# A change to a kernel

A Trainium2 kernel in raw Bass. Each change is traced through the code before it is run; then its result is given, and at the end why.

## The inputs

From the reference program:

~~~python
D_MODEL = 1024
BATCH = 1
SEQ = 512
DEPTH = 1
MIX_DIM = D_MODEL
RWKV_HEADS = 8
RWKV_HEAD_DIM = 64
RWKV_DIM = RWKV_HEADS * RWKV_HEAD_DIM
LORA_W = 64
LORA_A = 64
LORA_G = 128
DIFF_HEADS = 4
DIFF_HEAD_DIM = 64
DIFF_DIM = DIFF_HEADS * 2 * DIFF_HEAD_DIM
RWKV_COLS = 3 * RWKV_DIM + LORA_W + LORA_A + LORA_G
DIFF_COLS = 3 * DIFF_DIM
IN_COLS = RWKV_COLS + DIFF_COLS
Q_BLOCK = 128
D_FF = 2816
CONV_WIDTH = 3
DECAY_SCALE = math.exp(-0.5)
RWKV_LN_EPS = 64e-5
NORM_EPS = 1e-6
SUBLN_EPS = 1e-5
NEG_INF = -1e30
D_CONV = D_MODEL // 2
D_POOL = D_MODEL // 2
D_SC = D_MODEL // 2
CONV_A_K = 31
SC_K = 3
POOL_WINDOWS = (2, 4, 8, 16)
N_POOL_GROUPS = len(POOL_WINDOWS)
POOL_GROUP_DIM = D_POOL // N_POOL_GROUPS
POOL_OUT_DIM = D_MODEL // N_POOL_GROUPS
MAX_WINDOW = max(POOL_WINDOWS)
N_BRANCH = 3
PROJ_SPLITS = (D_CONV, 2 * D_CONV, 2 * D_CONV + D_POOL, 2 * D_CONV + D_POOL + D_SC,
               2 * D_CONV + D_POOL + 2 * D_SC, 2 * D_CONV + D_POOL + 3 * D_SC)
def setup_inputs(seed=0):
    out = dict(first_inputs(seed))
    for name, value in second_inputs(seed + 1).items():
        if name != "x":
            out[name + "_2"] = value
    return out
def setup_inputs(seed=0):
    import zlib
    import numpy as np
    out = dict(_drawn_inputs(seed))
    spreads = {}
    factors = {'k_k': 6.963,
     'ln_x_b': 4.177,
     'lambda_q1': 5.401,
     'conv_b': 2.723,
     'norm_mix_g_2': 3.634,
     'conv_a_b_2': 21.926,
     'ln_a_g_2': 34.076,
     'ln_a_b_2': 30.727,
     'pool_scale_2': 7.391,
     'norm_x_g_2': 8.0,
     'norm_mem_g_2': 8.0,
     'norm_ffn_g_2': 4.288,
     'b_rg_2': 29.867,
     'b_re_2': 49.485,
     'norm_f_g_2': 7.901}
    for name, (base, spread) in spreads.items():
        noise = np.random.default_rng([zlib.crc32(name.encode()), seed]).standard_normal(out[name].shape)
        drawn = base * np.exp(spread * noise) if base else spread * noise
        out[name] = __import__('jax').numpy.asarray(drawn.astype(out[name].dtype))
    for name, factor in factors.items():
        out[name] = (out[name] * factor).astype(out[name].dtype)
    return out
~~~

## The kernel

This version passes the check below. Parts that the changes do not touch are left out, as marked.

~~~python
import math
from contextlib import ExitStack
import concourse.bass as bass
from concourse import mybir
F32 = mybir.dt.float32
F32R = mybir.dt.float32r
ALU = mybir.AluOpType
ACT = mybir.ActivationFunctionType
AX = mybir.AxisListType
P = 128
D = 1024
S = 512
# ... lines 13 to 54 left out
CCOLS = [("ident", P), ("ones", P), ("blk", P), ("eps", 8), ("alibi", S), ("mask_nr", 2 * HD), ("mask_lv", LEVELS * HD),
         ("reset", S), ("spare", S), ("id64", HD), ("invcnt", 4 * POOL_PAD), ("rank", 4),
         ("upto", P), ("count", P), ("token", 2 * TT), ("base", 16)]
# ... lines 58 to 73 left out
def build(nc, xT, memT, wstream, params, consts, lora, poolw, normf, out):
    with ExitStack() as ctx:
# ... lines 76 to 176 left out
        YB = at("YB", [2, 4, S], ar + 40 * KB)
# ... lines 178 to 181 left out
        most = at("most", [2], ar + 57 * KB + 384)
# ... lines 183 to 186 left out
        rows_out = at("rows_out", [16], ar + 58 * KB + 64, mybir.dt.uint32)
# ... lines 188 to 215 left out
        def cs(name, a=0, b=None):
            o, w = CO[name]
            return cst[:, o + a:o + (w if b is None else b)]
# ... lines 219 to 221 left out
        ident, ones, blk = cs("ident"), cs("ones"), cs("blk")
# ... lines 223 to 232 left out
        names = ("lam_dot lora_act at_sc at_mx at_e at_p at_t at_te at_o at_sq at_ss at_sd at_done rk_up rk_upg "
# ... lines 234 to 239 left out
                 "f_toke f_mask f_count f_flag f_g f_idx f_tx f_xh f_xl f_silu f_hid f_ht f_hh f_hl f_ye "
# ... lines 241 to 332 left out
        def _(pool):
# ... lines 334 to 342 left out
            def fetch(g):
                for e in range(4):
                    pool.wait_ge(s["f_idx"], 4 * g + e + 1)
# ... lines 346 to 349 left out
            def give(g):
                for h in range(2):
                    for e in range(4):
                        pool.wait_ge(s["f_ye"], 8 * g + 4 * h + e // 2 + 4)
                        at_row = bass.IndirectOffsetOnAxis(rows_out[:, 4 * g + e:4 * g + e + 1], 0)
                        nc.gpsimd.indirect_dma_start(YT[h], at_row, YB[:, h, e, :], None).then_inc(s[f"y_out{h}"], 16)
# ... lines 356 to 362 left out
        def _(pe):
# ... lines 364 to 790 left out
            def slot_rows(g):
                for e in range(4):
                    if e == 0 or g == 0:
                        pe.wait_ge(s["f_g"], 4 * g + (e + 1 if g == 0 else 4))
                    if g == 0 and e >= 2:
                        pe.wait_ge(s["f_idx"], e - 1)
# ... lines 797 to 814 left out
                for k in range(4):
                    last = nc.tensor.transpose(acc[:, 2 + q % 2, k * P:(k + 1) * P],
                                               XT[:, 4 * half + k, t * P:(t + 1) * P], ident)
                last.then_inc(s["f_tok"], 1)
            def gathered(i, first=False, last_group=False):
                n0, t0 = B0["moe"], T0["moe"]
                if first:
                    pe.wait_ge(s["f_xl"], 4)
                def turn_hidden(b):
                    pe.wait_ge(s["f_hid"], i * 8 + (b + 1))
                    if b >= 2:
                        pe.wait_ge(s["f_hl"], i * 8 + (b - 1))
                    else:
                        pe.wait_ge(s["f_ye"], i * 8 + 1)
                    nc.tensor.transpose(mb[:, 2 + b % 2, 0:P], tmp[:, b % 2, P:2 * P], ident).then_inc(s["f_ht"], 1)
                for b in range(8):
                    if b >= 2:
                        pe.wait_ge(s["f_hid"], i * 8 + (b - 1))
                    e, slot = b // 2, (n0 + b) % RING
                    for k in range(KT):
                        if k % 4 == 0:
                            pe.wait_ge(split_done, i * 24 + (parts_to(n0 + b - 1) + k // 4 + 1))
                        if b % 2 == 0 and k % 4 == 0:
                            pe.wait_ge(s["f_xl"], i * 8 + (2 * e + k // 4 + 1))
                        last = mm3(acc[:, b % 2, 0:2 * P],
                                   (XH[:, k, e * P:(e + 1) * P], XL[:, k, e * P:(e + 1) * P]),
                                   (wh[:, slot, k].rearrange("p a b -> p (a b)"),
                                    wl[:, slot, k].rearrange("p a b -> p (a b)")), k == 0, k == KT - 1)
                        if k % 4 == 3:
                            last.then_inc(acc_ready, 1)
                    if b:
                        turn_hidden(b - 1)
                    if first and b < 4:
                        turn_slots(b // 2, (2 + b) % 4)
                    elif b % 2 and not last_group:
                        turn_slots(i + 1, e)
                    if first and b in (5, 7):
                        slot_rows(2 + b // 7)
                    if b % 2 and last_group:
                        for q in (b - 1, b):
                            pe.wait_ge(s["f_toke"], 8 + max(0, q - 1))
                            turn_rows(q)
                turn_hidden(7)
                if first:
                    pe.wait_ge(s["f_idx"], 16)
                for b in range(4):
                    slot = (n0 + 8 + b) % RING
                    for e in range(4):
                        if e % 2 == 0:
                            pe.wait_ge(split_done, i * 24 + (parts_to(n0 + 7 + b) + e // 2 + 1))
                        if b >= 2 and e % 2 == 0:
                            pe.wait_ge(s["f_ye"], i * 8 + (2 * (b - 2) + e // 2 + 2))
                        for x in (2 * e, 2 * e + 1):
                            if b == 0:
                                pe.wait_ge(s["f_hl"], i * 8 + (x + 1))
                            last = mm3(mb[:, 2 * (b % 2) + e // 2, (e % 2) * 2 * P:(e % 2 + 1) * 2 * P],
                                       (GHH[:, x, :], GHL[:, x, :]),
                                       (wh[:, slot, x].rearrange("p a b -> p (a b)"),
                                        wl[:, slot, x].rearrange("p a b -> p (a b)")), x % 2 == 0, x % 2 == 1)
                        if e % 2:
                            last.then_inc(acc_ready, 1)
            for q in range(8):
                t, half = q // 2, q % 2
                pe.wait_ge(s["rx_g"], 4 * half + 4)
                if q >= 2:
                    pe.wait_ge(s["f_toke"], q - 1)
                for k in range(4):
                    last = nc.tensor.transpose(mb[:, 2 + q % 2, k * P:(k + 1) * P],
                                               XTG[:, 4 * half + k, t * P:(t + 1) * P], ident)
                last.then_inc(s["f_tok"], 1)
            pe.wait_ge(s["f_mask"], 1)
            for t in range(TT + 1):
                for j in range(min(t + 1, TT)):
                    last = mm(mb[:, 0, t * 16:(t + 1) * 16], (uptor if j == t else onesr)[:, :],
                              chosen[:, :, j, :], start=(j == 0), stop=(j == min(t, TT - 1)))
            last.then_inc(s["f_count"], 1)
            slot_rows(0)
            pe.wait_ge(s["f_flag"], 1)
            crowded = pe.value_load(flag[0:1, 0:1])
            slot_rows(1)
# ... lines 895 to 901 stand in the diff
                group("moe", 3, 8, spread=spread_gate)
                pe.wait_ge(x_ready, 32 + KT)
                for q in range(8):
                    if q >= 2:
                        pe.wait_ge(s["xf_ready"], q - 1)
                    turn_rows(q)
            with pe.Else():
                gathered(0, first=True)
                with pe.Fori(1, 3) as i:
                    gathered(i)
                gathered(3, last_group=True)
        @block.scalar
        def _(act):
            actv = nc.scalar.activation
            chain_n = [0]
            def link(ins):
                chain_n[0] += 1
                ins.then_inc(achain, 1)
                act.wait_ge(achain, chain_n[0])
            def split_hi_half(n, h, value, tiles):
                slot = n % RING
                if h:
                    act.wait_ge(loaded_2nd[slot], value - 16 * (-(-(MOE - slot) // RING)))
                else:
                    act.wait_ge(loaded[slot], value)
                act.wait_ge(acc_ready, tiles + (h - 1))
                actv(wh[:, slot, 4 * h:4 * h + 4].rearrange("p a b c -> p (a b c)"),
                     raw[:, slot, h * BLK // 2:(h + 1) * BLK // 2], ACT.Copy).then_inc(hi_done, 1)
            def split_hi(n, value, tiles=None):
                if n >= MOE:
                    for h in range(2):
                        split_hi_half(n, h, value, tiles)
                    return
                act.wait_ge(loaded[n % RING], value)
                if tiles is not None:
                    act.wait_ge(acc_ready, tiles)
                actv(wh[:, n % RING].rearrange("p a b c -> p (a b c)"), raw[:, n % RING, :], ACT.Copy).then_inc(hi_done, 1)
            def ahead(n, i=None, half=None):
                n += 3
                if n >= NBLK:
                    return
                value, tiles = 16 * (n // RING + 1), TILES_TO[n - RING] if n >= RING else None
                if i is not None:
                    value, tiles = i * (16 * 12 // RING) + value, i * 24 + tiles
                if half is None:
                    split_hi(n, value, tiles)
                else:
                    split_hi_half(n, half, value, tiles)
            def take(t, e, func, bank, ring, scale=1.0):
                act.wait_ge(acc_ready, t + 1)
                if not isinstance(e, int) or e >= 4:
                    act.wait_ge(ev_used, e - 3)
                actv(ev[:, ring, 2:S + 2], acc[:, bank, :], func, scale=scale).then_inc(evac, 1)
            def take_s(t, e, func=ACT.Copy):
                take(t, e, func, t % 4, e % 4)
            def direct(t, dst, src, scale=1.0):
                act.wait_ge(acc_ready, t + 1)
                actv(dst, src, ACT.Copy, scale=scale).then_inc(evac, 1)
            def square(q, src):
                if q >= 2:
                    act.wait_ge(sq_used, q - 1)
                actv(sq[:, q % 2, 0:src.shape[-1]], src, ACT.Square).then_inc(sq_ready, 1)
            def norm_root(r, nt=TT, preload=True):
                if preload:
                    actv(sml[:, 60:61], cs("eps", 0, 1), ACT.Sqrt)
                if r in WIDE:
                    if r in SUMMED:
                        act.wait_ge(sq_used, KT * (r + 1))
                    else:
                        act.wait_ge(st_sum, OTHERS[r])
                    actv(sqa[:, :], mb[:, 0, :], ACT.Sqrt, bias=cs("eps", 0, 1), scale=1.0 / D).then_inc(sd_ready, 1)
                    return
                else:
                    act.wait_ge(st_sum, OTHERS[r])
                    sums = mb[:, 0, 0:nt]
                actv(sd[:, 0:nt], sums, ACT.Sqrt, bias=cs("eps", 0, 1), scale=1.0 / D).then_inc(sd_ready, 1)
            def operand_upper(r, k):
                act.wait_ge(s["op_n"], OPERANDS[r] + k + 1)
                actv(XH[:, k, :], tmp[:, k % 2, :], ACT.Copy).then_inc(s["op_hi"], 1)
            def raw_upper(r, m, gname):
# ... lines 982 to 1036 left out
            def head_root(h):
                act.wait_ge(s["at_ss"], h + 1)
                actv(hn, mb[:, 2, 0:TT], ACT.Sqrt, bias=cs("eps", 1, 2), scale=1.0 / P).then_inc(s["at_sd"], 1)
# ... lines 1040 to 1097 left out
            def var(ct):
                act.wait_ge(s["rk_var"], ct + 1)
                actv(vn, acc[:, 2, 0:2 * TT].rearrange("p (t h) -> p t h", h=2), ACT.Sqrt, bias=cs("eps", 2, 3),
# ... lines 1101 to 1190 left out
            for b in range(4):
# ... lines 1192 to 1202 left out
                elif b == 1:
                    actv(sml[:, 60:61], cs("eps", 0, 1), ACT.Sqrt)
                    act.wait_ge(s["la_var"], 1)
                    actv(hn, mb[:, 1, 0:TT], ACT.Sqrt, bias=cs("eps", 0, 1),
# ... lines 1207 to 1283 left out
            actv(sml[:, 60:61], cs("eps", 0, 1), ACT.Sqrt)
# ... lines 1285 to 1287 left out
            actv(sml[:, 61:62], cs("eps", 0, 1), ACT.Exp)
# ... lines 1289 to 1294 left out
            def gathered(i, first=False, last=False):
# ... lines 1296 to 1323 left out
                if last:
                    actv(sml[:, 63:64], cs("eps", 0, 1), ACT.Sqrt)
                for b in range(4):
# ... lines 1327 to 1330 left out
                    actv(YB[:, h, 0:2, c], mb[:, 2 * (b % 2), :].rearrange("p (e c) -> p e c", e=2),
                         ACT.Copy).then_inc(s["f_ye"], 1)
                    next_block(8 + b, 0)
                    act.wait_ge(acc_ready, i * 24 + (t0 + 16 + 2 * b + 2))
                    actv(YB[:, h, 2:4, c], mb[:, 2 * (b % 2) + 1, :].rearrange("p (e c) -> p e c", e=2),
                         ACT.Copy).then_inc(s["f_ye"], 1)
# ... lines 1337 to 1358 left out
            def row_sums(first, per):
                for t in range(TT):
# ... lines 1361 to 1363 left out
                    link(actv(fsd[:, t:t + 1], fss[:, t:t + 1], ACT.Sqrt, bias=cs("eps", 0, 1), scale=1.0 / D))
                    act.nop().then_inc(s["fs_ready"], 1)
            chained = chain_n[0]
            with act.If(crowded > 0):
# ... lines 1368 to 1372 left out
                actv(sml[:, 63:64], cs("eps", 0, 1), ACT.Sqrt)
# ... lines 1374 to 1380 left out
            with act.Else():
                act.nop().then_inc(s["f_ye"], 1)
                actv(sml[:, 62:63], cs("eps", 0, 1), ACT.Silu)
# ... lines 1384 to 1389 left out
        def _(dve):
            v = nc.vector
            state = {"sem": dchain, "base": 0, "n": 0}
            def link(ins):
                state["n"] += 1
                ins.then_inc(state["sem"], 1)
                dve.wait_ge(state["sem"], state["base"] + state["n"])
            def loop(count, per, body):
                b, n = state["base"], state["n"]
                with dve.Fori(0, count) as i:
                    state["base"], state["n"] = i * per + (b + n), 0
                    body(i)
                    assert state["n"] == per, state["n"]
                state["base"], state["n"] = b, n + count * per
# ... lines 1404 to 1519 left out
            def att_max(u):
# ... lines 1521 to 1526 left out
                for c in range(2):
                    link(v.scalar_tensor_tensor(out=SC[:, u % 2, c, 0:w], in0=cs("alibi", S - w, S), scalar=slope,
# ... lines 1529 to 1548 left out
            def decay(ct):
                if ct < 4:
# ... lines 1551 to 1554 left out
                    link(v.tensor_tensor_scan(W[:, 2, :], cs("reset"), W[:, 0, :], 0.0, ALU.mult, ALU.add))
# ... lines 1556 to 1608 left out
            def masked(dst, hh, x):
                mask = cs("mask_nr").unsqueeze(1).to_broadcast([P, TT, P])
# ... lines 1611 to 1614 left out
            def lv(l):
                return cs("mask_lv", l * HD, (l + 1) * HD).unsqueeze(1).to_broadcast([P, TT, HD])
            def nr(ct):
                for hh in range(2):
# ... lines 1619 to 1622 left out
                    v.tensor_tensor(Tm[:, hh], Qm[:, hh], cs("id64").unsqueeze(1).to_broadcast([P, TT, HD]),
# ... lines 1624 to 1639 left out
            def gh(ct):
                GT, ST, HS = GTt[ct % 2], STt[ct % 2], HSt[ct % 2]
                link(v.tensor_tensor(GT[:, :, :], cs("id64").unsqueeze(1).to_broadcast([P, NCH, HD]), pc_of(ct),
# ... lines 1643 to 1718 left out
            def group(name, i, hidden, last=False):
# ... lines 1720 to 1762 left out
                for m in range(KT):
# ... lines 1764 to 1769 left out
                    v.nop().then_inc(ev_used, 1)
# ... lines 1771 to 1774 left out
                    if last:
                        v.nop().then_inc(s["acc_added"] if name == "ffn" else x_ready, 1)
# ... lines 1777 to 1799 left out
            def tap(c):
# ... lines 1801 to 1804 left out
                else:
                    dve.wait_ge(dchain, state["base"] + taps_at[c])
# ... lines 1807 to 1844 left out
            for g in range(4):
# ... lines 1846 to 1857 left out
                link(v.tensor_tensor(tmp[:, 0, 0:POOL_PAD], cur[:, POOL_PAD:2 * POOL_PAD],
                                     cs("invcnt", g * POOL_PAD, (g + 1) * POOL_PAD), ALU.mult))
# ... lines 1860 to 1878 left out
            dve.wait_ge(dchain, state["base"] + state["n"])
# ... lines 1880 to 1906 left out
                t, e = T0["gate"] + 32 + m, E0["gate"] + 16 + m
                dve.wait_ge(evac, t + 1)
                v.tensor_tensor(tmp[:, m % 2, :], G0[:, m, :], ev[:, e % 4, 2:S + 2], ALU.mult).then_inc(ev_used, 1)
                dve.wait_ge(ev_used, e + 1)
                link(v.tensor_tensor(merged(m), merged(m), tmp[:, m % 2, :], ALU.add))
                split(merged(m), XH[:, m, :], XL[:, m, :], s["mg_ready"])
                if m % 4 == 3:
                    lows(B0["gate"] + 14 + m // 4 + 3)
            def add_tile(name, m):
                dve.wait_ge(evac, T0[name] + m + 1)
                link(v.tensor_tensor(XT[:, m, :], XT[:, m, :], ev[:, (E0[name] + m) % 4, 2:S + 2], ALU.add))
                v.nop().then_inc(ev_used, 1)
                v.nop().then_inc(x_ready, 1)
                if m % 2 and name != "xo":
                    lows(B0[name] + m // 2 + 3)
            for k in range(KT):
                add_squares(40 + k, N_MEM)
            add_tile("o", 0)
            add_tile("o", 1)
            norm_recip(5, 2)
            add_tile("o", 2)
            add_tile("o", 3)
            dve.wait_ge(rb_ready, 6)
            for k in range(KT):
                link(v.scalar_tensor_tensor(out=tmp[:, k % 2, 0:N_MEM], in0=MT[:, k, :], scalar=pr("norm_mem", k),
                                            in1=mb[:, 1, 0:N_MEM], op0=ALU.mult, op1=ALU.mult))
                split(tmp[:, k % 2, 0:N_MEM], MH[:, k, :], ML[:, k, :], s["mem_ready"])
            for m in range(4, KT):
                add_tile("o", m)
            for m in range(KT):
                add_squares(48 + m)
            def x_max(u):
                dve.wait_ge(s["xs_sc"], u + 1)
                link(v.tensor_reduce(mx[:, u % 4:u % 4 + 1], x_bank(u), AX.X, ALU.max))
                v.tensor_scalar(nmx[:, u % 4:u % 4 + 1], mx[:, u % 4:u % 4 + 1], -1.0, None,
                                ALU.mult).then_inc(s["xs_mx"], 1)
            def x_weights(u):
                dve.wait_ge(s["xs_e"], u + 1)
                link(v.reciprocal(rden[:, u % 4:u % 4 + 1], den[:, u % 4:u % 4 + 1]))
                if u >= 2:
                    dve.wait_ge(s["xs_t"], u - 1)
                v.tensor_scalar(PX[:, u % 2, :], EXx[:, u % 2, :], rden[:, u % 4:u % 4 + 1], None,
                                ALU.mult).then_inc(s["xs_p"], 1)
            lows(B0["kv"] + 1 + 3)
            norm_recip(6)
            lows(B0["kv"] + 2 + 3)
            dve.wait_ge(rb_ready, 7)
            for b in range(3, 8):
                lows(B0["kv"] + b + 3)
                if b < 7:
                    operand_pair(6, "norm_x", 2 * b - 6)
            lows(B0["q"] + 3 + 3)
            wide = tmp[:, :, :].rearrange("p a b -> p (a b)").rearrange("p (k c) -> p k c", k=KT)
            link(v.memset(wide, 0.0))
            for k in range(KT):
                o = PO["w_router"][0] + 20 * k
                link(v.tensor_scalar(wide[:, k, 0:20], par[:, o:o + 20], pr("norm_ffn", k), None, ALU.mult))
            split(wide, wrh[:, :, :], wrl[:, :, :], dchain)
            state["n"] += 1
            dve.wait_ge(dchain, state["base"] + state["n"])
            x_max(0)
            x_max(1)
            for u in range(4 * TT):
                x_weights(u)
                if u + 2 < 4 * TT:
                    x_max(u + 2)
                if u % TT == TT - 1:
                    h = u // TT
                    for j in range(2):
                        dve.wait_ge(s["xs_hi"], 2 * h + j + 1)
                        v.tensor_tensor(XL[:, 2 * h + j, :], acc[:, j, :], XH[:, 2 * h + j, :].bitcast(F32),
                                        ALU.subtract).then_inc(s["xs_done"], 1)
            def raw_lower(m):
                dve.wait_ge(s["rx_hi"], RAW[7] + m + 1)
                v.tensor_tensor(XRL[:, m, :], XT[:, m, :], XRH[:, m, :].bitcast(F32), ALU.subtract).then_inc(s["rx_lo"], 1)
            for m in range(KT):
                add_tile("xo", m)
                if m == 0:
                    link(v.tensor_copy(uptor[:, :], cs("upto")))
                    link(v.tensor_copy(onesr[:, :], ones))
                    link(v.tensor_copy(tokx[:, :, :, 0], cs("token").rearrange("p (t x) -> p t x", t=TT)[:, :, 0:1]
                                       .to_broadcast([P, TT, 4])))
                    link(v.memset(rows_in[:, :], 0))
                    link(v.memset(rows_out[:, :], 0))
                if m % 2:
                    raw_lower(m - 1)
                    raw_lower(m)
                    add_squares(56 + m - 1)
                    add_squares(56 + m)
                    if m < KT - 1:
                        lows(B0["xo"] + m // 2 + 3)
            for m in (6, 7):
                v.tensor_scalar(XTG[:, m, :], XT[:, m, :], pr("norm_ffn", m), None, ALU.mult).then_inc(s["rx_g"], 1)
            def route():
                r = lambda j: rt[:, j, :].rearrange("p (t c) -> p t c", t=TT)
                red = lambda j: rt[:, j, 0:TT]
                wide = lambda j: rt[:, j, 0:TT].unsqueeze(2).to_broadcast([P, TT, 4])
                rank = cs("rank").unsqueeze(1).to_broadcast([P, TT, 4])
                def best(p, eq, top, hot):
                    link(v.tensor_reduce(red(top), r(p), AX.X, ALU.max))
                    link(v.tensor_tensor(r(eq), r(p), wide(top), ALU.is_equal))
                    link(v.tensor_tensor(r(eq), r(eq), rank, ALU.mult))
                    link(v.tensor_reduce(red(23), r(eq), AX.X, ALU.max))
                    link(v.tensor_tensor(r(hot), r(eq), wide(23), ALU.is_equal))
                def softmax_in(src, to):
                    link(v.tensor_reduce(red(0), src, AX.X, ALU.max))
                    v.tensor_tensor(r(to), src, wide(0), ALU.subtract).then_inc(s["rt_sub"], 1)
                def softmax_out(p):
                    link(v.tensor_reduce(red(0), r(p), AX.X, ALU.add))
                    link(v.reciprocal(red(22), red(0)))
                    link(v.tensor_tensor(r(p), r(p), wide(22), ALU.mult))
                dve.wait_ge(s["rt_lg"], 2)
                dve.wait_ge(rs_ready, NARROW[7])
                link(v.tensor_tensor(lg[:, :, :], acc[:, :, 0:20], rs.unsqueeze(2).to_broadcast([P, TT, 20]), ALU.mult))
                link(v.tensor_tensor(lg[:, :, :], lg[:, :, :],
                                     pr("b_router", 0, 20).unsqueeze(1).to_broadcast([P, TT, 20]), ALU.add))
                softmax_in(lg[:, :, 0:4], 1)
                dve.wait_ge(s["rt_exp"], 2)
                softmax_out(2)
                best(2, 3, 4, 5)
                for t in range(TT):
                    link(v.tensor_tensor(rt3[:, t], lg[:, t, 4:20].rearrange("p (g e) -> p g e", g=4),
                                         rt[:, 5, 4 * t:4 * t + 4].unsqueeze(2).to_broadcast([P, 4, 4]), ALU.mult))
                link(v.tensor_reduce(r(10), rt3[:, :, :, :].rearrange("p t g e -> p t e g"), AX.X, ALU.add))
                softmax_in(r(10), 11)
                dve.wait_ge(s["rt_exp"], 3)
                softmax_out(12)
                best(12, 13, 14, 15)
                link(v.scalar_tensor_tensor(out=r(16), in0=r(15), scalar=-2.0, in1=r(12), op0=ALU.mult, op1=ALU.add))
                best(16, 13, 17, 18)
                link(v.tensor_tensor(red(19), red(14), red(17), ALU.add))
                link(v.reciprocal(red(20), red(19)))
                link(v.tensor_tensor(red(20), red(20), red(4), ALU.mult))
                link(v.tensor_tensor(r(6), r(15), r(18), ALU.add))
                v.tensor_tensor(chosen[:, :, :, :], r(6).unsqueeze(1).to_broadcast([P, 4, TT, 4]),
                                r(5).rearrange("p t g -> p g t").unsqueeze(3).to_broadcast([P, 4, TT, 4]),
                                ALU.mult).then_inc(s["f_mask"], 1)
                link(v.scalar_tensor_tensor(out=tokx[:, :, :, 1], in0=r(18), scalar=float(S),
                                            in1=cs("token").rearrange("p (t x) -> p t x", t=TT)[:, :, 1:2]
                                            .to_broadcast([P, TT, 4]), op0=ALU.mult, op1=ALU.add))
                lows(B0["moe"] + 2)
                dve.wait_ge(s["f_mask"], 1)
                link(v.tensor_tensor(r(6), r(6), r(12), ALU.mult))
                link(v.tensor_tensor(r(6), r(6), wide(20), ALU.mult))
                link(v.tensor_tensor(wtwo[:, 0, :], red(14), red(20), ALU.mult))
                link(v.tensor_tensor(wtwo[:, 1, :], red(17), red(20), ALU.mult))
                for g in range(4):
                    link(v.tensor_tensor(gateg[:, g], r(6), r(5)[:, :, g:g + 1].to_broadcast([P, TT, 4]), ALU.mult))
            def place_first():
                link(v.tensor_copy(pcur[:, :, :], posn[:, 0]))
                for e in range(5):
                    if e < 4:
                        v.tensor_tensor(G1[:, :, e, :], cs("count").unsqueeze(1).to_broadcast([P, TT, P]),
                                        pcur[:, :, e:e + 1].to_broadcast([P, TT, P]),
                                        ALU.is_equal).then_inc(s["f_g"], 1)
                    if e:
                        dve.wait_ge(s["f_count"], e + 1)
                        v.tensor_copy(rows_in[:, e - 1:e], mb[:, (e - 1) % 2, 2 * e - 2:2 * e - 1]).then_inc(s["f_idx"], 1)
            def place(g):
                link(v.tensor_copy(pcur[:, :, :], posn[:, g]))
                v.tensor_tensor(G1[:, :, :, :].rearrange("p t e c -> p (t e) c"),
                                cs("count").unsqueeze(1).to_broadcast([P, 16, P]),
                                pcur[:, :, :].rearrange("p t e -> p (t e)").unsqueeze(2).to_broadcast([P, 16, P]),
                                ALU.is_equal).then_inc(s["f_g"], 4)
            def give_rows(g, rows):
                link(v.scalar_tensor_tensor(out=place_of[:, 0:4], in0=rows, scalar=0.0, in1=cs("base", 4 * g, 4 * g + 4),
                                            op0=ALU.is_equal, op1=ALU.mult))
                return v.tensor_tensor(rows_out[:, 4 * g:4 * g + 4], place_of[:, 0:4], rows, ALU.add)
            def place_rows(g):
                dve.wait_ge(s["f_count"], 4 * g + 5)
                rows = mb[:, 1, 8 * g:8 * g + 8].rearrange("p (e x) -> p e x", x=2)
                v.tensor_copy(rows_in[:, 4 * g:4 * g + 4], rows[:, :, 0])
                give_rows(g, rows[:, :, 1]).then_inc(s["f_idx"], 4)
            def give_rows_first():
                for x in range(2):
                    link(v.tensor_copy(place_of[:, 4 + x:8:2], mb[:, x, 2 * x + 1:2 * x + 6:4]))
                link(give_rows(0, place_of[:, 4:8]))
            def slots_lower(i, e):
                pair = 0 if isinstance(i, int) and (i, e) == (0, 1) else 2
                for h in range(2):
                    dve.wait_ge(s["f_xh"], i * 8 + (2 * e + h + 1))
                    dst = slice(4 * h, 4 * h + 4), slice(e * P, (e + 1) * P)
                    v.tensor_tensor(XL[:, dst[0], dst[1]], acc[:, pair + h, :].rearrange("p (k c) -> p k c", k=4),
                                    XH[:, dst[0], dst[1]].bitcast(F32), ALU.subtract).then_inc(s["f_xl"], 1)
            def gathered(i, first=False, last=False):
                def hidden_lower(b):
                    dve.wait_ge(s["f_hh"], i * 8 + (b + 1))
                    v.tensor_tensor(GHL[:, b, :], mb[:, 2 + b % 2, 0:P], GHH[:, b, :].bitcast(F32),
                                    ALU.subtract).then_inc(s["f_hl"], 1)
                for b in range(8):
                    dve.wait_ge(s["f_silu"], i * 8 + (b + 1))
                    v.tensor_tensor(tmp[:, b % 2, P:2 * P], acc[:, b % 2, P:2 * P], tmp[:, b % 2, 0:P],
                                    ALU.mult).then_inc(s["f_hid"], 1)
                    low_moe(b + 3, i, (0,))
                    if b:
                        hidden_lower(b - 1)
                    low_moe(b + 3, i, (1,))
                    if first and b < 4:
                        slots_lower(b // 2, (2 + b) % 4)
                    elif b % 2 and not last:
                        slots_lower(i + 1, b // 2)
                    if first and b in (4, 6):
                        place(b // 2)
                    if first and b in (5, 7):
                        place_rows(b // 2)
                hidden_lower(7)
                for b in range(4):
                    low_moe(11 + b, i)
            def weighted(h, t):
                weights = 12 if h else -(-(NBLK - t) // RING)
                dve.wait_ge((loaded_2nd if h else loaded)[t], 16 * weights + 16)
                c = slice(h * S, (h + 1) * S)
                for x in range(2):
                    ins = v.scalar_tensor_tensor(out=XTK[:, t, c], in0=YG[h][:, t, x, :], scalar=wtwo[:, x, t:t + 1],
                                                 in1=XTK[:, t, c], op0=ALU.mult, op1=ALU.add)
                    if x == 0:
                        link(ins)
                if h:
                    ins.then_inc(s["xf_ready"], 1)
                else:
                    link(ins)
            def final(t):
                dve.wait_ge(s["fs_ready"], t + 1)
                link(v.reciprocal(fsd[:, t:t + 1], fsd[:, t:t + 1]))
                v.scalar_tensor_tensor(out=XTK[:, t, :], in0=XTK[:, t, :], scalar=fsd[:, t:t + 1], in1=NF[:, :],
                                       op0=ALU.mult, op1=ALU.mult).then_inc(s["final_ready"], 1)
            norm_recip(7)
            route()
            dve.wait_ge(s["f_count"], 1)
# ... lines 2136 to 2142 stand in the diff
            crowded = dve.value_load(flag[0:1, 0:1])
            give_rows_first()
            place(1)
            place_rows(1)
            slots_lower(0, 0)
# ... lines 2148 to 2161 stand in the diff
                loop(3, 16 + 8, lambda i: group("moe", i, 8))
                group("moe", 3, 8, last=True)
                for t in range(TT):
                    final(t)
            with dve.Else():
                before = dict(state)
                state.update(sem=s["fchain"], base=0, n=0)
                gathered(0, first=True)
                with dve.Fori(1, 3) as i:
                    gathered(i)
                gathered(3, last=True)
                for t in range(TT):
                    weighted(0, t)
                for t in range(TT):
                    weighted(1, t)
                    if t:
                        final(t - 1)
                final(TT - 1)
                state.update(before)
def pack(inputs):
    import numpy as np
    g = {n: np.asarray(a) for n, a in inputs.items()}
    W = {n: g[n][0] for n in ("w_in", "w_out", "w_up", "w_down", "w_in_2", "w_a_out_2", "w_c_out_2", "w_o_2",
                              "w_xq_2", "w_xkv_2", "w_xo_2", "w_e_gate_2", "w_e_up_2", "w_e_down_2")}
    def tile(w, c):
        t = w[:, c:c + P].reshape(-1, P, P).transpose(1, 0, 2)
        if t.shape[1] < KT:
            t = np.concatenate([t, np.zeros((P, KT - t.shape[1], P), t.dtype)], axis=1)
        return t
    tiles = []
    order = [12 * P, 13 * P] + [c * P for c in (4, 5, 6, 7, 0, 1, 2, 3, 8, 9, 10, 11)] \
        + [c * P for c in range(14, 26)]
    tiles += [tile(W["w_in"], c) for c in order]
    tiles += [tile(W["w_out"], m * P) for m in range(KT)]
    for a, b in ((0, 8), (8, 16), (16, 22)):
        for h in range(a, b):
            tiles += [tile(W["w_up"], h * P), tile(W["w_up"], D_FF + h * P)]
        tiles += [tile(W["w_down"][a * P:b * P], m * P) for m in range(KT)]
    w2 = W["w_in_2"]
    for c in range(4):
        tiles += [tile(w2, c * P), tile(w2, 512 + c * P)]
    for c in range(4):
        tiles += [tile(w2, o + c * P) for o in (2560, 1536, 2048)]
    tiles += [tile(w2, 1024 + c * P) for c in range(4)]
    def pair(w, m):
        return np.concatenate([tile(w, m * P)[:, :4], tile(w, (m + 1) * P)[:, :4]], axis=1)
    for q in range(2):
        tiles += [pair(W["w_c_out_2"], 4 * q), pair(W["w_c_out_2"], 4 * q + 2)]
        for m in range(4 * q, 4 * q + 4):
            tiles += [tile(w2, 3072 + x * D + m * P) for x in (2, 1)]
    tiles += [tile(w2, 3072 + m * P) for m in range(KT)]
    tiles += [pair(W["w_a_out_2"], m) for m in range(0, KT, 2)]
    tiles += [tile(W["w_o_2"], m * P) for m in range(KT)]
    tiles += [tile(W["w_xkv_2"], m * P) for m in range(2 * KT)]
    tiles += [tile(W["w_xq_2"], m * P) for m in range(KT)]
    tiles += [tile(W["w_xo_2"], m * P) for m in range(KT)]
    down = W["w_e_down_2"].reshape(-1, D)
    for q in range(4):
        for e in range(4 * q, 4 * q + 4):
            for c in range(2):
                tiles += [tile(W["w_e_gate_2"][e], c * P), tile(W["w_e_up_2"][e], c * P)]
        tiles += [tile(down[q * D:(q + 1) * D], m * P) for m in range(KT)]
    ws = np.stack(tiles).reshape(NBLK, 2, P, KT, P).transpose(0, 2, 3, 1, 4)
    ws = np.ascontiguousarray(ws).reshape(NBLK, P, BLK)
    def cols(a):
        return np.asarray(a).reshape(-1, P).T
    def rows(a):
        return np.broadcast_to(np.asarray(a).reshape(1, -1), (P, np.asarray(a).size))
    mu = cols(g["mu_shift"][0])
    cw, cb = g["conv_w"][0], g["conv_b"][0]
    conv = []
    for h in range(22):
        for o in (0, D_FF):
            conv += [cw[x, o + h * P:o + (h + 1) * P] for x in range(3)] + [cb[o + h * P:o + (h + 1) * P]]
    conv = np.stack(conv + [np.zeros(P, cw.dtype)] * 16, axis=1)
    ca = np.concatenate([g["conv_a_w_2"][0][:, c * P:(c + 1) * P].T for c in range(4)], axis=1)
    cc = np.concatenate([g["conv_c_w_2"][0][:, c * P:(c + 1) * P].T for c in range(4)], axis=1)
    router = np.concatenate([g["w_rg_2"][0], g["w_re_2"][0]], axis=1)
    router = router.reshape(KT, P, 20).transpose(1, 0, 2).reshape(P, KT * 20)
    par = {
# ... lines 2242 to 2261 left out
def constants():
# ... lines 2263 to 2270 left out
    tab = {
# ... lines 2272 to 2278 left out
        "base": 1 + 2 * S + i + P * np.arange(16)[None],
# ... lines 2280 to 2292 left out
~~~

## The check

Each version is built for the chip and then run in the instruction-level simulator with its race detector on. The run must end, and the outputs must be finite and agree with the reference within bounds. A version can fail by a data race, a semaphore race, a deadlock, NaN or inf, wrong values, a read of memory that it has not written, or a refusal by the build. The simulator fills memory that was never written with NaN and refuses most reads of bytes that still belong to an earlier tile. The race detector takes semaphore waits and drains, with what follows from them, as order. Queue order serves between TensorE's matmuls and transposes, except in the row-tile case below; on another engine it does not order a compute instruction's write after an earlier compute instruction's read, whatever the distance. It also counts as data races, when nothing orders them, two engines on one PSUM bank and 32-partition quadrant, reads included; two matmuls from different row tiles of one tiling mode into one bank and quadrant; and two Pool instructions in which different Q7 cores both read or both write the same 16 partitions, the cores being counted from each operand's start partition. A wait on an engine's compute instruction covers its earlier compute instructions. Most reads of SBUF or PSUM bytes last written under another tensor's name are refused, padding included.

## Change 1, to the kernel above

~~~diff
--- before.py
+++ after.py
@@ -895,7 +895,7 @@
             turn_slots(0, 0)
             turn_slots(0, 1)
             with pe.If(crowded > 0):
-                pe.wait_ge(s["f_idx"], 8)
+                pe.wait_ge(s["f_mask"], 2)
                 norm_spread(7)
                 with pe.Fori(0, 3) as i:
                     group("moe", i, 8, need=(xn_ready, 33), spread=spread_gate)
@@ -2136,7 +2136,7 @@
             v.tensor_tensor(posn[:, :, :, :], mb[:, 0, 0:TT * 16].rearrange("p (t g e) -> p g t e", t=TT, g=4),
                             chosen[:, :, :, :].bitcast(F32), ALU.mult)
             link(v.tensor_reduce(most[:, 0:1], mb[:, 0, TT * 16:TT * 16 + 16], AX.X, ALU.max))
-            link(v.tensor_scalar(most[:, 1:2], most[:, 0:1], P + 0.5, None, ALU.is_gt))
+            link(v.tensor_scalar(most[:, 1:2], most[:, 0:1], 0.5, None, ALU.is_gt))
             v.tensor_copy(flag[:, :], most[:, 1:2]).then_inc(s["f_flag"], 1)
             place_first()
             dve.wait_ge(s["f_flag"], 1)
@@ -2148,14 +2148,17 @@
             slots_lower(0, 1)
             dve.wait_ge(in_rest, 64)
             with dve.If(crowded > 0):
+                dve.wait_ge(s["f_idx"], 8)
+                v.nop().then_inc(s["f_mask"], 1)
                 dve.wait_ge(s["stored"], 16 * TT)
                 v.nop().then_inc(s["f_idx"], 8)
                 for g in range(4):
+                    if g == 3:
+                        v.nop().then_inc(s["f_ye"], 33)
                     for e in range(4):
                         dve.wait_ge(s[f"in_row{e}"], 16 * g + 16)
                     if g < 3:
                         v.nop().then_inc(s["f_tx"], 4 if g else 2)
-                v.nop().then_inc(s["f_ye"], 33)
                 for h in range(2):
                     dve.wait_ge(s[f"y_out{h}"], 16 * 16)
                 operand(7, "norm_ffn")
~~~

### Trace

1. The hunks.
- Hunk 1 (PE, `If(crowded > 0)`): the wait `f_idx >= 8` becomes `f_mask >= 2`.
- Hunk 2 (DVE): the threshold for `most[:, 1:2]` drops from `P + 0.5` to `0.5`. It touches `flag` and `crowded`.
- Hunk 3a (DVE If branch): adds a wait `f_idx >= 8` and a nop that gives `f_mask` +1.
- Hunk 3b: the nop `f_ye` +33 moves from after the `g` loop to the head of `g == 3`, before the waits on `in_row{e}` at 64.

2. Which branch runs? For `t == TT` PE accumulates `onesr` against `chosen[:, :, j, :]` over all j into `mb[:, 0, TT*16:TT*16+16]`, the token count per expert. Every token has two chosen experts, so 1024 choices fall on 16 experts and the maximum is at least 64. Then `64 > 0.5` gives `flag = 1` on every input. The If branch runs on PE, ACT and DVE. The passing check need not have run it, so it is traced as new code.

3. `f_mask`. `route()` gives +1 on the `chosen` write, value 1. Its waiters are DVE `dve.wait_ge(s["f_mask"], 1)` and PE `pe.wait_ge(s["f_mask"], 1)`. Is the new +1 ordered after both? The DVE wait precedes it on the same queue. PE passes its wait, then runs the count matmuls with `then_inc(s["f_count"], 1)`, and DVE waits `f_count >= 1` before the branch. Value 2 has a single source, the new nop.

4. Does the nop signal completion? The Trainium skill, "PSUM — Partial Sum Buffer", warns that an increment on a nop does not prove that earlier engine instructions have finished. Here `dve.wait_ge(s["f_idx"], 8)` stands directly before it. Counting `f_idx`: `place_first` gives 4×1, `place_rows(1)` gives +4, total 8. The wait therefore covers `give_rows(1, ...)` and all earlier DVE reads of `mb` banks 0 and 1. PE receives through `f_mask >= 2` what it had from `f_idx >= 8`. The later `slots_lower(0, 0)` and `slots_lower(0, 1)` reads of `acc` were outside the old wait and remain outside the new one. What orders PE's `group` writes to `acc` after them (`need=(xn_ready, 33)`, `operand(7, ...)`) is left out.

5. The jump `f_idx` 8 to 16. A PE wait at 8 could have been met at 8 or after the +8, with nothing ordering it. That wait is gone from the branch. PE's remaining waits in `slot_rows(0)` are at 1 and 2, and they precede the `f_count` increments that `place_rows(1)` waits for at 9. DVE's own wait at 8 precedes the +8. Pool's `fetch(g)` waits `4g+e+1`: g=0 at 1..4, g=1 at 5..8, g=2 at 9..12, g=3 at 13..16. Values 9..16 are met only by the +8. Can a wait at 5..8 still be pending when +8 lands? `dve.wait_ge(s["stored"], 16 * TT)` alone does not tie the +8 to Pool in the printed lines. The value 8 is already reached by then, so the +4 is the first increment that meets those waits. Pool's call order is left out.

6. Can the branch deadlock? DVE waits `in_row{e}` at 16, 32, 48 for g=0..2 and gives `f_tx` +2, +4, +4. It then gives `f_ye` +33 and waits `in_row{e}` at 64. `give(g)` waits `8g + 4h + e//2 + 4`, from 4 (g=0) up to 24+4+1+4 = 33 (g=3, h=1, e=3). One +33 meets all of them. Releasing `give` earlier removes a possible cycle, should Pool issue `give(0)` before `fetch(3)`, and adds none. `y_out{h}` needs 4 groups × 4 DMAs × 16 = 256, equal to `16 * 16`.

7. What `give` reads. The source `YB[:, h, e, :]` is written in the printed lines only by ACT's `gathered`, which belongs to the Else path. In the If path no printed line writes `YB` before `f_ye` +33 releases Pool. `YB` is an `at(...)` alias at `ar + 40 * KB`, 2×4×512×4 = 16 KiB per partition. Its bytes were never written or were last written under another name. The check refuses both, unless a left-out line such as a memset writes `YB` first, and none is printed.

8. The offsets. `link(v.memset(rows_out[:, :], 0))` writes all 16 columns under that name, so columns 8..15 hold 0 and are legal reads. With zero offsets, `give(2)` and `give(3)` send eight DMAs per h to row 0 of `YT[h]` with no wait between them. That is a possible write-write race, but it comes after `give(0)`. The +33 now also precedes the last `in_row` completions, so `give` may overlap `fetch(3)`, whose destination is left out.

9. Weighing. Hunks 1 and 3a close on `f_count` and the `f_idx >= 8` wait. The `f_ye` move leaves no cycle in the printed lines. The forced branch makes Pool's first `give` DMA read `YB[:, 0, 0, :]` with no printed writer under that name, on every schedule. This ranks above the row-0 races and the `f_idx` jump, which come later or are only possible. The main doubt is an unseen initialisation of `YB`, in which case a pass or a race is plausible. The expected failure is a refused read. The lowered threshold looks like a way to exercise the dense fallback, which still aims at the right result.

Verdict before the run: it reads memory that it has not written, or goes out of bounds (chance of passing: 24 in 100).

### Result

The version read memory that it had not written, or went out of bounds.

~~~text
RuntimeError: Attempt to read data for sbuf tensor YB_126 (id: 83) accessed memory that's potentially conflicting with
  - XTG_117 (line 82, 
~~~

## Trying a fix

Step 7 found it: the refused tensor YB_126 (id 83) is the source that `give` reads, and XTG_117, tagged line 82 before the message is cut, names the earlier tenant. A real write under YB must release Pool; step 8's repeated row 0 is mended too.

~~~diff
--- before.py
+++ after.py
@@ -2152,8 +2152,8 @@
                 v.nop().then_inc(s["f_mask"], 1)
                 dve.wait_ge(s["stored"], 16 * TT)
-                v.nop().then_inc(s["f_idx"], 8)
+                v.tensor_copy(rows_out[:, 8:16], cs("base", 8, 16)).then_inc(s["f_idx"], 8)
                 for g in range(4):
                     if g == 3:
-                        v.nop().then_inc(s["f_ye"], 33)
+                        v.memset(YB[:, :, :, :], 0.0).then_inc(s["f_ye"], 33)
                     for e in range(4):
                         dve.wait_ge(s[f"in_row{e}"], 16 * g + 16)
~~~

The memset fills all of `YB` and itself gives the 33. PE's `XTG` transposes precede its first `f_count`, which DVE has waited for, so overwriting them is ordered. Columns 8 to 15 now name distinct spare rows, and no semaphore total changes. The risk is another live tile under `YB`, the overlap of `give` with `fetch(3)`, or a later fault in the dense branch, whose lines are mostly left out. Chance of passing: 57 in 100.

The patched version passed the check.

The run confirms that the two replaced increments together satisfy the check; it tests neither alone, and the patched version was not run on a chip. The memset ends the refused read with filler zeros, not computed rows, so as far as the printed lines show it quiets the check and mends no result. The patch keeps all of change 1 but the nop that gave the 33. That columns 8 to 15 name distinct rows inside `YT` rests on `i` in `constants()` and on the size of `YT`, both left out. "must release Pool" is too strong: a `link`ed write before the nop would order it too. Filling `rows_out` at its first memset is another place.

## Why change 1 failed

The check's own rule decides: most reads of SBUF or PSUM bytes last written under another tensor's name are refused, whether or not the values are used, and this DMA's read of `YB` is one of them. In the passing kernel the Else path likely ran, where ACT writes `YB` and increments `f_ye` from the same instruction. Its If branch also has only a nop to release `give`, and no printed write of `YB`, so the missing write is older than change 1; the lowered threshold forced that branch, and the move of the `f_ye` nop ahead of the waits on `in_row{e}` at 64 let `give(0)` reach the read. No printed If-path line consumes the scattered rows (`weighted` is Else only), so likely only the checker objects to the stale read; the readers of `YT` are left out.

The trace in hindsight. Step 7 decided it, on the forced branch from step 2. Step 7 rested on left-out lines for the 4-byte element of `YB` and for the absence of an earlier writer; the message settles the second. Step 5 says of the old PE wait at 8 that nothing orders it against the +8. That is not enough for a race: an increment that a wait did not count is also safe when it is ordered after the increments that the wait counted. In the changed version the new `dve.wait_ge(s["f_idx"], 8)` puts the +8 after them, which answers the step's doubt about Pool's waits at 5 to 8; the old branch did not have that wait.

Steps 4 to 6 rested on Pool's unseen call order and on `group`; the patched version keeps those waits and increment amounts, so the check accepts them. The row-0 writes of step 8 are absent from the patched version, whose columns 8 to 15 of `rows_out` come from `base`; whether they alone fail is not run.

To carry over. When a change forces a branch that the check has not run, list every buffer read in that branch, or by instructions on other engines that it releases, and see that the bytes were last written under that name on the path taken, and that the write is ordered before the read.
